# A change to a kernel

A Trainium2 kernel in raw Bass. Each change is traced through the code before it is run; then its result is given, and at the end why.

## The inputs

From the reference program:

~~~python
D_MODEL = 1024
BATCH = 1
SEQ = 512
DEPTH = 1
PLE_DIM = 256
EPS = 1e-6
RET_HEADS = 4
RET_QK_DIM = 256
RET_V_DIM = 512
RET_CHUNK = 128
RET_ROPE_BASE = 10000.0
DIL_GROUPS = ((128, 1), (512, 4), (2048, 16))
DIL_SLOTS = 8
DIL_HEAD_DIM = 64
DIL_BLOCK = 128
ROPE_THETA = 500000.0
ROPE_DIM = DIL_HEAD_DIM // 4
D_FF = 4 * D_MODEL
RET_QK_W = RET_HEADS * RET_QK_DIM
RET_V_W = RET_HEADS * RET_V_DIM
DIL_HEADS = len(DIL_GROUPS) * DIL_SLOTS
DIL_W = DIL_HEADS * DIL_HEAD_DIM
DIL_OUT_W = DIL_SLOTS * DIL_HEAD_DIM
SPLITS = (RET_QK_W, RET_QK_W, RET_V_W, RET_V_W, DIL_W, DIL_W, DIL_W, D_MODEL, D_MODEL)
IN_W = RET_QK_W * 2 + RET_V_W * 2 + DIL_W * 3 + D_MODEL * 2
DEPTH_2 = 2
GRID_W = 64
CTX_LEN = 256
N_MIXERS = 4
ROPE_BASE = 10000.0
NORM_EPS = 1e-6
NEG_INF = -1e30
Q_BLOCK = 128
NA_HEADS = 16
NA_HEAD_DIM = D_MODEL // NA_HEADS
NA_WIN_ROWS = 8
NA_WIN_COLS = 16
RW_HEAD = 64
RW_HEADS = D_MODEL // RW_HEAD
RW_DECAY_LORA = 64
RW_ICLR_LORA = 64
RW_GATE_LORA = 128
def setup_inputs(seed=0):
    out = dict(first_inputs(seed))
    for name, value in second_inputs(seed + 1).items():
        if name != "x":
            out[name + "_2"] = value
    return out
def setup_inputs(seed=0):
    import zlib
    import numpy as np
    out = dict(_drawn_inputs(seed))
    spreads = {}
    factors = {'b_gate': 8.0,
     'g_post_mix': 4.268,
     'g_pre_mlp': 4.537,
     'g_post_mlp': 5.379,
     'g_pre_ple': 8.0,
     'b_ple_gate': 8.0,
     'g_post_ple': 5.427,
     'norm1_g_2': 3.559,
     'norm2_g_2': 4.53,
     'ada_b_2': 5.082,
     'na_q_g_2': 8.0,
     'na_k_g_2': 8.0,
     'na_rpb_2': 8.0,
     'rw_w1_2': 8.0,
     'rw_w2_2': 8.0,
     'rw_a0_2': 3.246,
     'rw_a1_2': 3.929,
     'rw_a2_2': 3.831,
     'rw_k_k_2': 11.959,
     'rw_ln_g_2': 22.198,
     'rw_ln_b_2': 64.0}
    for name, (base, spread) in spreads.items():
        noise = np.random.default_rng([zlib.crc32(name.encode()), seed]).standard_normal(out[name].shape)
        drawn = base * np.exp(spread * noise) if base else spread * noise
        out[name] = jnp.asarray(drawn.astype(out[name].dtype))
    for name, factor in factors.items():
        out[name] = (out[name] * factor).astype(out[name].dtype)
    return out
~~~

## The kernel

This version passes the check below. Parts that the changes do not touch are left out, as marked.

~~~python
from contextlib import ExitStack
import numpy as np
import concourse.bass as bass
from concourse import mybir
F32 = mybir.dt.float32
BF16 = mybir.dt.bfloat16
I32 = mybir.dt.int32
U32 = mybir.dt.uint32
ALU = mybir.AluOpType
ACT = mybir.ActivationFunctionType
AX = mybir.AxisListType.X
P = 128
D = 1024
KD = D // P
SEQ = 512
LT = SEQ // P
CTX = 256
CT = CTX // P
NT = LT + CT
TOK = SEQ + CTX
# ... lines 21 to 41 left out
EXPERTS = 16
ROUTE_ROWS = 32
ROUTE_COLS = [2 * 128, 128]
CAP_L, CAP_C = 2 * SEQ // EXPERTS, 2 * CTX // EXPERTS
SLOTS = CAP_L + CAP_C
D_EXP = 1024
ROUTES = 4
RW_PAIRS = 8
CH = 64
RW_LEVELS = 6
RW_TILES = 2
# ... lines 53 to 57 left out
RING = 3
SLOT = KD * W
PIECE = D_EXP
PIECES = RING * SLOT // PIECE
# ... lines 62 to 67 left out
QW = D // QUARTERS
assert PIECES % GROUP == 0 and HALF == 2 * CAP_C
def constants():
# ... lines 71 to 114 left out
    for n in range(RW_LEVELS):
        half = 1 << n
# ... lines 117 to 127 left out
        self.number, self.bank, self.width = number, bank, width
        self.engine, self.count, self.before = engine, count, before
class JobPlan:
    def __init__(self):
        self.jobs, self.at, self.holder, self.taken = {}, 0, [None] * 8, {"act": 0, "dve": 0}
    def add(self, engine, *key, width=1, bank=None):
        if bank is None:
            if width == 2 and self.at % 2:
                self.at += 1
            bank = self.at % 8
            self.at += width
        before = [self.holder[bank + i] for i in range(width) if self.holder[bank + i]]
        self.taken[engine] += 1
        job = Job(len(self.jobs), bank, width, engine, self.taken[engine], before)
        for i in range(width):
            self.holder[bank + i] = job
        assert key not in self.jobs, key
        self.jobs[key] = job
# ... lines 146 to 150 left out
TILES = [NT, LT]
# ... lines 152 to 154 left out
NORMS = {"dil": LT, "mlp": LT, "ple": LT, "na": NT, "moe0": NT, "rw": NT, "moe1": LT}
# ... lines 156 to 160 left out
    plan = JobPlan()
# ... lines 162 to 259 left out
def plan_experts(plan, norm, l):
    norm(f"moe{l}")
# ... lines 262 to 266 left out
        plan.add("dve", "moe_slot_c", l)
    def gather(e, half):
# ... lines 269 to 280 stand in the diff
    gather(0, 1)
    for e in range(EXPERTS):
# ... lines 283 to 296 left out
        elif l == 0:
            turn_selection(e)
        route(e + 2)
        last = "dve" if e == EXPERTS - 1 else "act"
        plan.add(last, "moe_y", l, e, bank=2)
        if l == 0:
            plan.add(last, "moe_y_c", l, e, bank=3)
    for i, key in enumerate(scatter_keys(l)):
# ... lines 305 to 431 left out
        for half in range(2):
# ... lines 433 to 439 left out
        for part in range(4):
# ... lines 441 to 466 left out
COLUMNS = {}
# ... lines 468 to 470 left out
N_COLUMNS = sum(n for _, n in COLUMNS.values())
def build(nc, a, out, debug=None):
    plan = plan_jobs()
# ... lines 474 to 476 left out
    def sem(name):
        if name not in signals:
            signals[name] = nc.alloc_semaphore(name)
        return signals[name]
# ... lines 481 to 484 left out
    ident = sb("ident", P)
    ring_flat = ring[:, :, :].rearrange("p a b -> p (a b)")
    ones = sb("ones", P)
    cols = sb("cols", N_COLUMNS)
# ... lines 489 to 491 left out
    arena = sb("arena", ARENA)
    class Carve:
        def __init__(self, at=0):
            self.at = at
        def take(self, *shape, dt=F32):
            n = int(np.prod(shape))
            assert self.at + n <= ARENA, (self.at, n)
            v = arena[:, self.at:self.at + n]
            self.at += n
            if dt != F32:
                v = v.bitcast(dt)
            names = "abcd"[:len(shape)]
            if len(shape) > 1:
                v = v.rearrange(f"p ({' '.join(names)}) -> p {' '.join(names)}", **dict(zip(names[1:], shape[1:])))
            return v
    def col(name, k=0):
        at, _ = COLUMNS[name]
# ... lines 509 to 512 left out
    filled = sem("psum_filled")
# ... lines 514 to 516 left out
    def full(eng, *key):
        eng.wait_ge(filled, plan[key].number + 1)
        return bank(plan[key])
    def taken(eng, *key):
        eng.wait_ge(freed[plan[key].engine], plan[key].count)
    def free(ins, *key):
        done[plan[key].engine] += 1
        assert done[plan[key].engine] == plan[key].count, key
        ins.then_inc(freed[plan[key].engine], 1)
    done = {"act": 0, "dve": 0, "pe": 0}
    n_pieces = 2 * EXPERTS * EXPERT_PIECES
    piece_landed = [sem(f"piece_landed_{i}") for i in range(PIECES)]
# ... lines 529 to 544 left out
    part = m.at
# ... lines 546 to 602 left out
    na_v = Carve(na_at).take(LT, W)
    na_s, na_p = n.take(2, W), n.take(2, W)
    first_na, first_na_o = ([name for name, _, _ in loads].index(x) for x in ("na_proj", "na_o"))
# ... lines 606 to 617 left out
    def half_size(*shape):
        v = n.take(int(np.prod(shape)) // 2).bitcast(BF16)
        names = "abcd"[:len(shape)]
        return v.rearrange(f"p ({' '.join(names)}) -> p {' '.join(names)}", **dict(zip(names[1:], shape[1:])))
    n = Carve()
# ... lines 623 to 642 stand in the diff
    n = Carve(keep)
    affT, workT, sumT = n.take(SEQ), n.take(SEQ), n.take(SEQ)
    logit_t = n.take(2 * P)
    n = Carve(0)
    y_l, y_c = n.take(2, W), n.take(2, QW)
    moe_gate = n.take(2, D)
    y_gate, y_gate_c = n.take(W), n.take(QW)
    n = Carve()
    hT_rw = n.take(KD, TOK)
    xx = n.take(KD, TOK)
    xs = [n.take(KD, TOK), n.take(KD, TOK)]
    xn_rw = xs[1].rearrange("p k t -> p (k t)").rearrange("p (t d) -> p t d", d=D)
    lowT = n.take(TOK)
    staging = n.take(RW_STAGES, W)
    RW_IN, at = {}, 0
    for q in ("r", "g", "k", "v", "w0", "w1", "a0", "a1"):
        nt = LT if q in "rg" else NT
# ... lines 660 to 662 left out
    n = Carve()
# ... lines 664 to 695 left out
    x_dram = nc.dram_tensor("moe_x_dram", [TOK, D], F32).ap()
# ... lines 697 to 705 left out
    USES = list(NORMS)
    tiles_before = {u: sum(NORMS[x] for x in USES[:i]) for i, u in enumerate(USES)}
# ... lines 708 to 710 left out
    def norm_place(use, t):
        return tiles_before[use] + (NORM_ORDER[use].index(t) if use in NORM_ORDER else t) + 1
    def h_ready(eng, use, t):
# ... lines 714 to 716 left out
        elif use == "na" and t >= LT:
            eng.wait_ge(sem("ctx_landed"), 16)
        elif i <= len(POSTS):
            eng.wait_ge(sem("post_added"), (i - 1) * LT + t + 1)
        elif use == "moe0":
            eng.wait_ge(sem("na_added"), NT + t + 1)
        elif use == "rw":
            taken(eng, "moe_add", 0, EXPERTS - 1, *(("lat", t, 1) if t < LT else ("ctx", QUARTERS - 1, 0)))
        else:
            eng.wait_ge(sem("rw_added"), LT + t + 1)
# ... lines 727 to 734 stand in the diff
            for n in range(2):
                for t in range(LT if q == "r" else NT):
                    yield q, n, t, ("rw_proj", q, n, t)
# ... lines 738 to 750 left out
    low_slot = {q: [name for name, _, _ in loads].index(f"rw_low_{q}") % RING for q in "wa"}
# ... lines 752 to 759 left out
    first_rw, first_rw_o = ([name for name, _, _ in loads].index(x) for x in ("rw_proj", "rw_o"))
    @block.sync
    def _(sp):
        sp.dma_start(h[:, 0:LT, :], a["x"].rearrange("(t p) d -> p t d", p=P)).then_inc(sem("x_landed"), 16)
        sp.wait_ge(sem("const_landed"), 16 * 6)
        goes_on = 0
        def experts(l):
            n = n_pieces // 2
            full(sp, *(("na_o", 1, NT - 1) if l == 0 else ("rw_o", 1, LT - 1)))
            for i in range(l * n, (l + 1) * n):
# ... lines 770 to 778 stand in the diff
            if f >= 2:
                taken(sp, "na_score", (f - 1) * NT - 1)
            for hd in (2 * f, 2 * f + 1):
                for r in range(ROWS):
                    sp.dma_start(na_bias[hd % 4][16 * r:16 * r + 16, 0:3, :],
# ... lines 784 to 786 left out
        for i, (_, pieces, _) in enumerate(loads):
            if i == first_rw:
                experts(0)
            if first_rw <= i < first_rw + RING:
                full(sp, "moe_y_c", 0, EXPERTS - 1)
            elif i >= RING:
                last = loads[i - RING][2]
                if last:
                    full(sp, *last)
                else:
                    goes_on += 1
                    sp.wait_ge(used, goes_on)
            if i == first_rw_o:
                taken(sp, "rw_ot", RW_PAIRS - 1)
            for src, at, k, n in pieces:
                if first_na_o <= i < first_na_o + 2 and at:
                    taken(sp, *(("na_score", NA_UNITS - NT - 1) if i == first_na_o else ("na_out", NA_UNITS - 1)))
                    if i > first_na_o:
                        sp.wait_ge(sem("mod_stored"), 64 * ADA_JOBS[0] + 16 * ADA_JOBS[1])
                dst = ring[:, i % RING, at:at + k * n].rearrange("p (k n) -> p k n", n=n)
                sp.dma_start(dst, src).then_inc(landed[i % RING], 16)
# ... lines 808 to 810 left out
        for t in range(LT):
            taken(sp, "moe_add", 1, EXPERTS - 1, "lat", t, 1)
            sp.dma_start(out[t * P:(t + 1) * P, :], h[:, t, :]).then_inc(sem("out_stored"), 16)
        sp.wait_ge(sem("out_stored"), 16 * LT)
    slot_count, landed_at = [0] * RING, []
    for i, (_, pieces, _) in enumerate(loads):
# ... lines 817 to 819 left out
    def _(pool):
# ... lines 821 to 836 left out
        def load_bias(l, n):
            rows = ada_rows[l][n % len(ada_rows[l])]
            src = a["ada_b"][l, n * ADA_COLS[l]:(n + 1) * ADA_COLS[l]]
            if l == 0:
                for lo, part in ada_parts(l):
                    pool.dma_start(rows[lo:lo + 2, :], src[part].partition_broadcast(2)).then_inc(sem(f"ada_0_bias_landed_{n % 2}"), 16)
            else:
                pool.dma_start(rows, src.partition_broadcast(2)).then_inc(sem(f"ada_1_bias_landed_{n % len(ada_rows[l])}"), 16)
        def store_mod(l, n):
            ways = len(ada_rows[l])
            taken(pool, "ada", l, n)
            to, rows = mod_dram[l][:, n * ADA_COLS[l]:(n + 1) * ADA_COLS[l]], ada_rows[l][n % ways]
            if l == 0:
                for lo, part in ada_parts(l):
                    pool.dma_start(to[:, part], rows[lo:lo + 2, :]).then_inc(sem("mod_stored"), 16)
# ... lines 852 to 903 left out
        def experts(l):
            use = f"moe{l}"
            nt = TILES[l]
            h_ready(pool, use, nt - 1)
            if l == 0:
                nc.gpsimd.memset(router[:, :, :], 0.0).then_inc(sem("router_zeroed"), 1)
# ... lines 910 to 924 stand in the diff
                pool.dma_start(y_gate[n * HALF:(n + 1) * HALF, :], mod_dram[l, 0, 5 * D + n * W:5 * D + (n + 1) * W].partition_broadcast(HALF)
                               ).then_inc(sem("moe_gate_landed"), 16)
            for n in range(QUARTERS):
                pool.dma_start(y_gate_c[n * CAP_C:(n + 1) * CAP_C, :], mod_dram[l, 1, 5 * D + n * QW:5 * D + (n + 1) * QW].partition_broadcast(CAP_C)
# ... lines 929 to 939 stand in the diff
            taken(pool, "moe_y_c", 0, e)
            if e:
                pool.wait_ge(sem("moe_rows_added"), 32 * e)
            else:
                pool.wait_ge(sem("moe_y_zeroed"), 16 * LT // CT + 16)
            for ways, y, at in ((2, y_l, chosen_half), (QUARTERS, y_c, chosen_quarter)):
# ... lines 946 to 956 stand in the diff
            pool.dma_start(acc[:, t, :], y_dram[t * P:(t + 1) * P, :]).then_inc(sem(f"moe_sum_landed_{t}"), 16)
        squashed = 0
        uses = [0] * RW_STAGES
        for i, (q, n, t, key) in enumerate(spilled_jobs()):
# ... lines 961 to 965 left out
            pairs = slice(n * W // P, (n + 1) * W // P)
# ... lines 967 to 976 left out
        def load_pair(p, names, rows, signal):
            for q in names:
                pool.dma_start(RW_IN[q][p % 2], spill[q][p]
                               ).then_inc(sem(f"{signal}_{p % 2}"), 16)
            pool.dma_start(rw_rows[:, p % 2, rows], a["rw_rows"][rows, p * P:(p + 1) * P].partition_broadcast(P)
                           ).then_inc(sem(f"{signal}_{p % 2}"), 16)
# ... lines 983 to 995 left out
        def link(ins):
            pool_step[0] += 1
            ins.then_inc(sem("pool_step"), 1)
            pool.wait_ge(sem("pool_step"), pool_step[0])
# ... lines 1000 to 1014 left out
        def weigh_bonus(p):
# ... lines 1016 to 1024 left out
            for _ in range(2):
                link(G.tensor_tensor(w, w, across(k_a, LT), ALU.subtract))
            link(G.tensor_tensor(w, w, I["k"][:, 0:LT], ALU.mult))
            for _ in range(2):
# ... lines 1029 to 1041 left out
            if 1 <= p < RW_PAIRS - 1:
                pool.wait_ge(sem("rw_read_out"), p)
                load_late(p + 1)
# ... lines 1045 to 1050 stand in the diff
        act_step = [0]
        def link(ins):
            act_step[0] += 1
            ins.then_inc(sem("act_step"), 1)
            act.wait_ge(sem("act_step"), act_step[0])
        def norm_square(use, t):
            h_ready(act, use, t)
            A(norm_of[use][0][:, t, :], h[:, t, :], ACT.Square, accum_out=stats[:, t:t + 1]).then_inc(sem("norm_squared"), 1)
# ... lines 1059 to 1066 left out
        def norm_turned(use):
            _, dst = norm_of[use]
            nt = NORMS[use]
            if use in norm_mod:
                act.wait_ge(sem("modulation"), norm_mod[use][0] + 1)
                for s in range(1 if nt == LT else 2):
                    for k in range(KD):
                        scale, shift = modulation(use, s, k)
# ... lines 1075 to 1099 left out
        A(turns, ang, ACT.Sin, scale=0.5).then_inc(sem("angle_sin"), 1)
# ... lines 1101 to 1198 left out
        for i in range(NA_STEPS + 2):
# ... lines 1200 to 1207 left out
            if i >= 2:
                j = i - 2
                half, t = divmod(j, NT)
# ... lines 1211 to 1227 left out
        for i in range(NA_UNITS + 1):
# ... lines 1229 to 1236 left out
            if j >= 0:
# ... lines 1238 to 1241 left out
                free(A(na_ph[:, b, :, 0:nk], ps, ACT.Copy), "na_pt", j)
# ... lines 1243 to 1245 left out
                free(A(na_share[:, b, :], ps, ACT.Copy), "na_share", j)
        turn_mod(1)
        def experts(l):
            use = f"moe{l}"
            nt, m = TILES[l], SLOTS if l == 0 else CAP_L
# ... lines 1251 to 1264 stand in the diff
                for k in range(4):
                    for s in range(1 if l else 2):
                        lo, hi = (0, CAP_L) if s == 0 else (CAP_L, SLOTS)
                        scale, shift = modulation(use, s, 4 * half + k)
                        ins = A(x_chosen[:, b, 4 * half + k, lo:hi], ps[:, k, lo:hi], ACT.Identity, bias=shift, scale=scale)
                free(ins, "moe_gather", l, e, half)
                if half and l:
                    turn_selection(e)
            def turn_selection(e):
                ps = full(act, "moe_selt", l, e)[:, 0:nt * P]
                free(A(selT[:, e % 2, 0:nt * P], ps, ACT.Copy), "moe_selt", l, e)
            gather(0, 0)
            gather(0, 1)
            for e in range(EXPERTS):
# ... lines 1279 to 1287 left out
                free(A(hidT[:, :, 0:m], ps, ACT.Copy), "moe_ht", l, e)
# ... lines 1289 to 1293 left out
                    break
                taken(act, "moe_gates", l, e)
# ... lines 1296 to 1305 stand in the diff
        low_act = {"w": ACT.Tanh, "a": ACT.Copy, "g": ACT.Sigmoid}
        low_done = set()
        for i, (q, n, t, key) in enumerate(spilled_jobs()):
            if q[0] in "wag" and q[0] not in low_done:
                low_done.add(q[0])
                free(A(lowT, full(act, "rw_low", q[0])[:, 0:TOK], low_act[q[0]]), "rw_low", q[0])
# ... lines 1312 to 1318 left out
            free(A(dst, full(act, *key), ACT.Copy), *key)
# ... lines 1320 to 1358 left out
        for p in range(RW_PAIRS):
            goes_on = p + 1 < RW_PAIRS
            for g in range(RW_GROUPS):
                for lv in range(1, RW_LEVELS):
                    beside = rw_step_beside(p, g, lv)
                    for z in range(2):
                        ps = two_banks(full(act, "rw_m", p, g, z, lv), P).rearrange("p c (j s) -> p c j s", j=RW_TILES)
                        free(A(invT[z].rearrange("p j c s -> p c j s"), ps, ACT.Copy), "rw_m", p, g, z, lv)
                        if lv == RW_LEVELS - 1:
                            ps = two_banks(full(act, "rw_x", p, g, z, lv), W)[:, :, KEPT:KEPT + P].rearrange("p c (j s) -> p c j s", j=RW_TILES)
                            act.wait_ge(sem("rw_last_x_set"), 2)
                            half = slice(CH // 2 * z, CH // 2 * (z + 1))
# ... lines 1371 to 1400 left out
                for z in range(2):
                    tiles = tkT[z][:, RW_TILES * g:RW_TILES * (g + 1), :].rearrange("p j (c s) -> p c j s", c=2)
# ... lines 1403 to 1410 left out
    def _(dve):
        V = nc.vector
        dve_step = [0]
        def link(ins):
            dve_step[0] += 1
            ins.then_inc(sem("dve_step"), 1)
            dve.wait_ge(sem("dve_step"), dve_step[0])
        def norm_part(use, lo, hi):
            xn, _ = norm_of[use]
            dve.wait_ge(sem("norm_squared"), norm_place(use, hi - 1))
# ... lines 1421 to 1423 left out
            for t in range(lo, hi):
                V.tensor_scalar(xn[:, t, :], h[:, t, :], stats[:, t:t + 1], None, ALU.mult).then_inc(sem("normed"), 1)
        def post_add(use, t, std):
            F, _ = post_of[use]
# ... lines 1428 to 1449 left out
        def ada(l, n):
            ways = len(ada_rows[l])
            dve.wait_ge(sem(f"ada_{l}_bias_landed_{n % ways}"), (64, 16)[l] * (n // ways + 1))
# ... lines 1453 to 1608 left out
        for i in range(NA_STEPS):
# ... lines 1610 to 1619 left out
            V.tensor_tensor(x, x, rw_s[:, 16 + 8 * b:24 + 8 * b].unsqueeze(2).to_broadcast([P, 8, HD]), ALU.mult).then_inc(sem("na_normed"), 1)
# ... lines 1621 to 1677 left out
        for n in range(2):
            if n == 1:
                modulation_gain(1)
            for t in range(NT):
                i = n * NT + t
                ps = full(dve, "na_o", n, t)
                sl = slice(n * W, (n + 1) * W)
# ... lines 1685 to 1689 left out
                if n == 1:
                    norm_part("moe0", t, t + 1)
        def experts(l):
# ... lines 1693 to 1710 stand in the diff
            groups = tok // ROUTE_COLS[l]
            got = slice(0, ROUTE_ROWS * groups)
            ps = full(dve, "moe_logit_t", l)[got, 0:ROUTE_COLS[l]]
# ... lines 1714 to 1717 left out
            link(V.tensor_reduce(stats[:, 24:24 + nt].rearrange("p (j a) -> p j a", j=groups), ps, AX, ALU.max))
            most = stats[:, 24:24 + nt].unsqueeze(2).to_broadcast([P, nt, EXPERTS])
            free(V.tensor_tensor(by_group(logit[:, 0:nt]), ps, by_group(most), ALU.subtract), "moe_logit", l)
# ... lines 1721 to 1723 left out
            link(V.tensor_reduce(stats[:, 32:32 + nt], logit[:, 0:nt], AX, ALU.add))
            link(V.reciprocal(stats[:, 24:24 + nt], stats[:, 32:32 + nt]))
            V.tensor_tensor(aff[:, 0:nt], logit[:, 0:nt], stats[:, 24:24 + nt].unsqueeze(2).to_broadcast([P, nt, EXPERTS]),
                            ALU.mult).then_inc(sem("moe_affinity"), 1)
            E, C = slice(0, EXPERTS), slice(ROUTE_ROWS, ROUTE_ROWS + EXPERTS)
# ... lines 1729 to 1735 left out
            for n in range(CAP_L // 8):
                R = slice(0, rows) if n < CAP_C // 8 else E
# ... lines 1738 to 1741 left out
            R = slice(0, rows)
            link(V.tensor_scalar(workT[R, :], workT[R, :], 0.0, None, ALU.is_lt))
            link(V.tensor_tensor_scan(sumT[R, :], ones[R, 0:1].to_broadcast([rows, SEQ]), workT[R, :], 0.0, ALU.mult, ALU.add))
            link(V.tensor_tensor(sumT[R, :], sumT[R, :], workT[R, :], ALU.mult))
            V.tensor_scalar(sumT[R, :], sumT[R, :], -1.0, None, ALU.add).then_inc(sem("moe_numbered"), 1)
            for key, tiles in (("moe_slot", slice(0, LT)), ("moe_slot_c", slice(LT, nt)))[:len(streams)]:
                ps = full(dve, key, l)[:, 0:(tiles.stop - tiles.start) * EXPERTS]
                free(V.tensor_copy(slot[:, tiles].rearrange("p t e -> p (t e)"), ps), key, l)
                taken(dve, key, l)
# ... lines 1751 to 1774 stand in the diff
            def scatter(e):
                for kind, t, n in scatter_keys(l):
                    ps = full(dve, "moe_add", l, e, kind, t, n)
                    to = h if e == EXPERTS - 1 else acc
                    if kind == "lat":
# ... lines 1780 to 1784 left out
                    elif e == EXPERTS - 1:
# ... lines 1786 to 1791 left out
            silus = len(streams) + 1
            select(0)
            rest = aff[:, 0:nt]
            for part in range(3):
                ins = V.tensor_copy(aff_part[:, 0:nt, :, part], rest)
                if part < 2:
# ... lines 1798 to 1810 stand in the diff
                before = (l * EXPERTS * 3 if l else 0) + e * silus
                for n in range(2):
# ... lines 1813 to 1815 left out
                    free(V.tensor_tensor(x, ps[HALF:P, :], x, ALU.mult), "moe_up", l, e, n)
                if l == 0:
# ... lines 1818 to 1829 stand in the diff
                    taken(dve, "moe_add", l, EXPERTS - 2, "lat", t, 1)
                else:
                    dve.wait_ge(sem(f"moe_sum_landed_{t}"), 16)
                link(V.tensor_tensor(acc[:, t, :], acc[:, t, :], moe_gate[:, int(t >= LT), :], ALU.mult))
                V.tensor_tensor(h[:, t, :], h[:, t, :], acc[:, t, :], ALU.add).then_inc(sem("moe_added"), 1)
            e = EXPERTS - 1
# ... lines 1836 to 1842 stand in the diff
        norm_part("rw", LT, NT)
        def mix(i, q, k, hi):
# ... lines 1845 to 1847 left out
        def sum_neighbours(k, lo, hi):
# ... lines 1849 to 1851 left out
            link(V.scalar_tensor_tensor(xx[:, k, lo:hi], xx[:, k, lo:hi], 0.5, hT_rw[:, k, lo:hi], ALU.mult, ALU.subtract))
        order = "rkvwag"
        for k in range(KD):
            taken(dve, "turn", "rw", 0, k)
            sum_neighbours(k, 0, SEQ)
            mix(0, "r", k, SEQ)
        taken(dve, "turn", "rw", 1, KD - 1)
        every = slice(0, KD)
        sum_neighbours(every, SEQ, TOK)
# ... lines 1861 to 1868 left out
        for i, (q, n, t, key) in enumerate(spilled_jobs()):
# ... lines 1870 to 1883 left out
        def unit_keys(p, part):
# ... lines 1885 to 1890 left out
            elif part == 3:
                V.tensor_reduce(rw_s[:, 0:12], heads(e_pos), AX, ALU.add).then_inc(sem("rw_kk_squared"), 1)
# ... lines 1893 to 1897 left out
        def scale(p, kind, z):
            I, _ = pair(p)
# ... lines 1900 to 1903 left out
            by = {"R": I["r"], "K": kk, "B": e_pos, "T": e_pos}[kind]
# ... lines 1905 to 1908 left out
            V.tensor_tensor(to, to, by, ALU.mult).then_inc(sem("rw_scaled"), 1)
        scaled = [0]
        def sum_bonus(p):
            dve.wait_ge(sem("rw_bonus_weighed"), p + 1)
            V.tensor_reduce(bonus[:, p % 2, :], heads(yd[0]), AX, ALU.add).then_inc(sem("rw_bonus_ready"), 1)
# ... lines 1914 to 1946 left out
        def group_start(p, g):
# ... lines 1948 to 1951 left out
            lat = RW_TILES * g >= CT
# ... lines 1953 to 2021 left out
        for part in range(1, 5):
# ... lines 2023 to 2026 left out
        for p in range(RW_PAIRS):
            for g in range(RW_GROUPS):
                group_start(p, g)
                for lv in range(1, RW_LEVELS):
# ... lines 2031 to 2040 left out
                    for z in range(0 if last else 2):
                        ps = two_banks(full(dve, "rw_join", p, g, z, lv), W)[:, :, KEPT:KEPT + CH].rearrange("p h (j a b) -> p j h a b", j=RW_TILES, b=1 << lv)
                        T = halves(inv[z], lv, z)
# ... lines 2044 to 2060 left out
        for part in range(1, 7):
# ... lines 2062 to 2077 left out
    def _(pe):
        mm, turn = nc.tensor.matmul, nc.tensor.transpose
# ... lines 2080 to 2086 left out
        def open_(*key):
            for before in plan[key].before:
                pe.wait_ge(freed[before.engine], before.count)
            return bank(plan[key])
        def close(ins, *key):
            assert done["pe"] == plan[key].number, (key, done["pe"], plan[key].number)
            done["pe"] += 1
            ins.then_inc(filled, 1)
        def product(key, lhs, rhs, nk, ncol=W, first=True):
# ... lines 2096 to 2099 left out
        def norm(use):
            xn, _ = norm_of[use]
            for s, tiles in enumerate((range(LT), range(LT, NT))[:1 + (NORMS[use] == NT)]):
                for k in range(KD):
                    ps = open_("turn", use, s, k)
                    for t in tiles:
                        pe.wait_ge(sem("normed"), norm_place(use, t))
# ... lines 2107 to 2109 left out
        def turned(use, k, x, s=0):
# ... lines 2111 to 2294 left out
        for i in range(NA_STEPS + 2):
            if i < NA_STEPS:
                half, t = divmod(i, NT)
# ... lines 2298 to 2365 left out
        def experts(l):
# ... lines 2367 to 2372 left out
            for k in range(KD):
                taken(pe, "turn", use, int(nt == NT), k)
# ... lines 2375 to 2381 left out
            for at in range(n // P):
                ins = turn(ps[:, at * rows:(at + 1) * rows], logit_t[0:rows, at * P:(at + 1) * P], ident[0:rows, 0:rows])
            close(ins, "moe_logit", l)
            ps = open_("moe_afft", l)
            pe.wait_ge(sem("moe_affinity"), l + 1)
            for t in range(nt):
                row, at = (0, t * P) if t < LT else (ROUTE_ROWS, (t - LT) * P)
                ins = mm(ps[row:row + EXPERTS, at:at + P], aff[:, t, :], ident[:, :], start=True, stop=True)
            close(ins, "moe_afft", l)
            pe.wait_ge(sem("moe_numbered"), l + 1)
            for key, row, tiles in (("moe_slot", 0, LT), ("moe_slot_c", ROUTE_ROWS, nt - LT))[:2 - l]:
                ps, rows = open_(key, l), slice(row, row + EXPERTS)
                for t in range(tiles):
                    ins = turn(ps[:, t * EXPERTS:(t + 1) * EXPERTS], sumT[rows, t * P:(t + 1) * P], ident[rows, rows])
# ... lines 2396 to 2422 stand in the diff
                return lat, ctx
            def turn_selection(e):
                ps = open_("moe_selt", l, e)
                for copies in copies_of(e):
                    for t in range(nt):
                        for rows, slots, tiles in copies:
                            if t in tiles:
# ... lines 2430 to 2436 stand in the diff
                    pe.wait_ge(sem("moe_aff_split"), l + 1)
                for s, copies in enumerate(copies_of(e)):
                    for rows, slots, tiles in copies:
                        for t in tiles:
                            ins = mm(ps[rows, cols * s:cols * (s + 1)], sel[e % 2][:, t, slots], aff_part[:, t, e, 0:cols],
                                     start=(t == tiles[0]), stop=(t == tiles[-1]))
                close(ins, "moe_gates", l, e)
            def scatter(e, part):
                b = e % 2
                mine = [key for i, key in enumerate(scatter_keys(l)) if part is None or scatter_group(l, i) == part]
                if mine[0] == ("lat", 0, 0):
                    taken(pe, "moe_selt", l, e)
                    taken(pe, *(("moe_y", l, e) if l else ("moe_y_c", l, e)))
                for kind, t, n in mine:
                    if kind == "lat":
                        rows = slice(n * HALF, (n + 1) * HALF)
                        ins = mm(open_("moe_add", l, e, kind, t, n), selT[rows, b, t * P:(t + 1) * P], y_l[rows, b, :], start=True, stop=True)
# ... lines 2454 to 2456 left out
                for t in range(LT, NT):
                    for key in own:
                        rows, to = slice(key[1] * CAP_C, (key[1] + 1) * CAP_C), slice((t - LT) * QW, (t - LT + 1) * QW)
# ... lines 2460 to 2462 left out
            def land(i):
                pe.wait_ge(piece_landed[i % PIECES], 16 * (i // PIECES + 1))
# ... lines 2465 to 2491 left out
            def down(e, g):
                no = (l * EXPERTS + e) * EXPERT_GROUPS + UP_GROUPS + g
                if g == 0:
                    open_("moe_y", l, e)
                ks = range(GROUP * g, GROUP * (g + 1))
                for k in ks:
                    w = land(no * GROUP + k - ks[0])
                    for n in range(2):
                        ps = bank(plan["moe_y", l, e])[n * HALF:(n + 1) * HALF, :]
                        ins = mm(ps, hidT[:, k, 0:CAP_L], w[:, n * W:(n + 1) * W], start=(k == 0), stop=(k == KD - 1))
                if g == DOWN_GROUPS - 1:
                    close(ins, "moe_y", l, e)
                if l == 0:
                    ps = open_("moe_y_c", l, e) if g == 0 else bank(plan["moe_y_c", l, e])
                    for k in ks:
                        w = piece(no * GROUP + k - ks[0])
                        for j in range(QUARTERS):
                            ins = mm(ps[j * CAP_C:(j + 1) * CAP_C, 0:QW], hidT[:, k, CAP_L:SLOTS], w[:, j * QW:(j + 1) * QW], start=(k == 0), stop=(k == KD - 1))
                    if g == DOWN_GROUPS - 1:
# ... lines 2511 to 2522 stand in the diff
                taken(pe, "moe_gather", l, e, 1)
                for g in range(UP_GROUPS):
# ... lines 2525 to 2531 left out
                for k in range(KD):
                    ins = turn(ps[:, k, 0:CAP_L], s1[HALF:P, k * P:(k + 1) * P], ident[HALF:P, HALF:P])
                if l == 0:
                    for k in range(4):
                        for n in range(2):
                            rows = slice(HALF + n * CAP_C, HALF + (n + 1) * CAP_C)
                            ins = turn(ps[:, 4 * n + k, CAP_L:SLOTS], s1_c[rows, k * P:(k + 1) * P], ident[rows, rows])
                close(ins, "moe_ht", l, e)
                if e + 1 < EXPERTS:
# ... lines 2541 to 2547 stand in the diff
                    down(e, g)
            scatter(EXPERTS - 1, None)
# ... lines 2550 to 2653 left out
        def products(p, g):
            lat = RW_TILES * g >= CT
# ... lines 2656 to 2706 left out
        for p in range(RW_PAIRS):
            late_landed(pe, p)
            taken(pe, "rw_side", p, "T", 1)
            for g in range(RW_GROUPS):
                products(p, g)
                for lv in range(1, RW_LEVELS):
                    beside = rw_step_beside(p, g, lv)
                    for z in range(2):
# ... lines 2715 to 2720 left out
                        for n in range(RW_TILES):
                            for hd, c, to, rows in quadrants:
                                j = n if hd == 0 else RW_TILES - 1 - n
                                at = KEPT + CH * (j - hd)
                                T = inv[z][rows, j].rearrange("p h s -> p (h s)")
# ... lines 2726 to 2733 left out
                    for z in range(2 if lv < RW_LEVELS - 1 else 0):
# ... lines 2735 to 2737 left out
                        X = xl[z].rearrange("p c j s -> p (c j s)")
# ... lines 2739 to 2820 left out
~~~

## The check

Each version is built for the chip and then run in the instruction-level simulator with its race detector on. The run must end, and the outputs must be finite and agree with the reference within bounds. A version can fail by a data race, a semaphore race, a deadlock, NaN or inf, wrong values, a read of memory that it has not written, or a refusal by the build. The simulator fills memory that was never written with NaN and refuses most reads of bytes that still belong to an earlier tile.

## Change 1, to the kernel above

~~~diff
--- before.py
+++ after.py
@@ -269,12 +269,11 @@
         plan.add("act", "moe_gather", l, e, half, bank=(3, 7 if l == 0 else 1)[half])
         if half and l:
             turn_selection(e)
-            plan.add("dve", "moe_gates", l, e, bank=0)
     def turn_selection(e):
         plan.add("act", "moe_selt", l, e, width=2, bank=6)
     def route(e):
-        if l == 0 and e < EXPERTS:
-            plan.add("dve", "moe_gates", l, e, bank=6)
+        if e < EXPERTS:
+            plan.add("dve", "moe_gates", l, e, bank=0 if l else 6)
     route(0)
     route(1)
     gather(0, 0)
@@ -623,20 +622,20 @@
     xn_moe = n.take(NT, D)
     hT_moe = n.take(KD, TOK)
     x_rows = [Carve(n.at + b * D).take(D) for b in range(2)]
-    x_part = [half_size(NT, D) for _ in range(3)]
+    n.take(2, D)
     router = n.take(KD, ROUTE_ROWS)
     logit, aff = n.take(NT, EXPERTS), n.take(NT, EXPERTS)
     aff_part = half_size(NT, EXPERTS, 6)
     ident_b = half_size(P)
     top8, slot, slot_no = n.take(8), n.take(NT, EXPERTS), n.take(CAP_L + 3)
     row_of, half_of, quarter_of = (slot_no[:, CAP_L + i:CAP_L + i + 1] for i in range(3))
-    gates = n.take(2, 2)
     chosen = n.take(ROUTES, 2, 2)
     chosen_row, chosen_half, chosen_quarter = (n.take(ROUTES, dt=U32) for _ in range(3))
     sel = [half_size(NT, SLOTS) for _ in range(2)]
     x_chosen = n.take(2, KD, SLOTS)
     hidT = n.take(KD, SLOTS)
-    keep = n.at
+    keep = 4 * KD * TOK
+    n = Carve(keep)
     selT = n.take(2, TOK)
     s1, s1_c = n.take(D), n.take(W)
     acc = hT_moe.rearrange("p k t -> p (k t)").rearrange("p (t d) -> p t d", d=D)
@@ -727,8 +726,8 @@
     def ada_parts(l):
         n = ADA_COLS[l] // ADA_WAYS
         return [(P // ADA_WAYS * j, slice(j * n, (j + 1) * n)) for j in range(ADA_WAYS)]
-    def gate_of(l, e, s):
-        return gates[:, e % 2, s:s + 1] if l else chosen[:, e % ROUTES, s, 0:1]
+    def gate_of(e, s):
+        return chosen[:, e % ROUTES, s, 0:1]
     strip0 = [int(np.clip(16 * j - 8, 0, GRID - STRIP)) for j in range(BLOCKS)]
     def spilled_jobs():
         for q in "rkv":
@@ -770,9 +769,9 @@
                 if i >= l * n + PIECES and i % GROUP == 0:
                     group_free(sp, (i - PIECES) // GROUP)
                 sp.dma_start(piece(i), expert_piece(a, i)).then_inc(piece_landed[i % PIECES], 16)
-                if i == PIECES - 1:
-                    for t in range(NT):
-                        sp.wait_ge(sem("normed"), tiles_before["moe0"] + t + 1)
+                if i == l * n + PIECES - 1:
+                    for t in range(TILES[l]):
+                        sp.wait_ge(sem("normed"), tiles_before[f"moe{l}"] + t + 1)
                         sp.dma_start(x_dram[t * P:(t + 1) * P, :], xn_moe[:, t, :]).then_inc(sem("moe_x_stored"), 16)
         def load_rpb(f):
             sp.wait_ge(sem("strip_stored"), 16 * 48)
@@ -910,15 +909,8 @@
                 pool.wait_ge(sem("router_zeroed"), 1)
             pool.dma_start(router[:, :, 0:EXPERTS], a["moe_router"][l].rearrange("(k p) e -> p k e", p=P)).then_inc(sem("moe_landed"), 16)
             pool.dma_start(slot_no, a["slot_no"]).then_inc(sem("moe_landed"), 16)
-            if l:
-                pool.wait_ge(sem("moe_affinity"), l + 1)
-                for t in range(nt):
-                    pool.wait_ge(sem("moe_part_1"), t + 1)
-                    nc.gpsimd.tensor_tensor(xn_moe[:, t, :], xn_moe[:, t, :], x_part[1][:, t, :], ALU.subtract).then_inc(sem("moe_last_rest"), 1)
-                pool.wait_ge(sem("moe_part_2"), nt)
-            else:
-                full(pool, "turn", use, 1, KD - 1)
-                pool.wait_ge(sem("moe_x_stored"), 16 * NT)
+            full(pool, "turn", use, int(nt == NT), KD - 1)
+            pool.wait_ge(sem("moe_x_stored"), 16 * (l * NT + nt))
             for s in range(2):
                 pool.dma_start(moe_gate[:, s, :], mod_dram[l, s, 5 * D:6 * D].partition_broadcast(P)).then_inc(sem("moe_gate_landed"), 16)
             for n in range(2):
@@ -929,11 +921,12 @@
                                ).then_inc(sem("moe_gate_landed"), 16)
         def by_token(ap):
             return bass.IndirectOffsetOnAxis(ap=ap, axis=0)
-        def fetch_rows(e):
-            pool.wait_ge(sem("moe_indexed"), e + 1)
+        def fetch_rows(l, e):
+            m = CAP_L if l else SLOTS
+            pool.wait_ge(sem("moe_indexed"), l * EXPERTS + e + 1)
             if e >= 2:
-                full(pool, "moe_gather", 0, e - 2, 1)
-            pool.indirect_dma_start(x_rows[e % 2][0:SLOTS, :], None, x_dram, by_token(chosen_row[0:SLOTS, e % ROUTES:e % ROUTES + 1])
+                full(pool, "moe_gather", l, e - 2, 1)
+            pool.indirect_dma_start(x_rows[e % 2][0:m, :], None, x_dram, by_token(chosen_row[0:m, e % ROUTES:e % ROUTES + 1])
                                     ).then_inc(sem(f"moe_rows_landed_{e % 2}"), 16)
         def add_rows(e):
             taken(pool, "moe_y", 0, e)
@@ -946,11 +939,11 @@
                 pool.indirect_dma_start(y_dram.rearrange("t (n d) -> (t n) d", n=ways), by_token(at[:, e % ROUTES:e % ROUTES + 1]),
                                         y[:, e % 2, :], None, compute_op=ALU.add).then_inc(sem("moe_rows_added"), 16)
         experts(0)
-        fetch_rows(0)
-        fetch_rows(1)
+        fetch_rows(0, 0)
+        fetch_rows(0, 1)
         for e in range(EXPERTS - 1):
             if e + 2 < EXPERTS:
-                fetch_rows(e + 2)
+                fetch_rows(0, e + 2)
             add_rows(e)
         pool.wait_ge(sem("moe_rows_added"), 32 * (EXPERTS - 1))
         for t in range(NT):
@@ -1045,6 +1038,8 @@
         taken(pool, "rw_ot", RW_PAIRS - 1)
         pool.dma_start(rw_gate, mod_dram[1, 0, 2 * D:3 * D].partition_broadcast(P)).then_inc(sem("rw_gate_landed"), 16)
         experts(1)
+        for e in range(EXPERTS):
+            fetch_rows(1, e)
     @block.scalar
     def _(act):
         A = nc.scalar.activation
@@ -1251,14 +1246,8 @@
             norm_tiles(use, *((t, t + 1) for t in range(nt)))
             norm_turned(use)
             A(ident_b, ident[:, :], ACT.Copy).then_inc(sem("moe_ident"), 1)
-            for t in range(nt if l else 0):
-                act.wait_ge(sem("moe_rest"), t + 1)
-                A(x_part[1][:, t, :], xn_moe[:, t, :], ACT.Copy).then_inc(sem("moe_part_1"), 1)
             act.wait_ge(sem("moe_logit_less_max"), l + 1)
             A(logit, logit, ACT.Exp).then_inc(sem("moe_exp"), 1)
-            for t in range(nt if l else 0):
-                act.wait_ge(sem("moe_last_rest"), t + 1)
-                A(x_part[2][:, t, :], xn_moe[:, t, :], ACT.Copy).then_inc(sem("moe_part_2"), 1)
             def gather(e, half):
                 b = e % 2
                 ps = full(act, "moe_gather", l, e, half).rearrange("p (k s) -> p k s", k=4)
@@ -1296,10 +1285,10 @@
                 if l == 0 and e >= 2:
                     act.wait_ge(sem("moe_rows_added"), 32 * (e - 1))
                 ps = full(act, "moe_y", l, e)
-                free(A(y_l[:, e % 2, :], ps, ACT.Copy, scale=gate_of(l, e, 0)), "moe_y", l, e)
+                free(A(y_l[:, e % 2, :], ps, ACT.Copy, scale=gate_of(e, 0)), "moe_y", l, e)
                 if l == 0:
                     ps = full(act, "moe_y_c", l, e)[:, 0:QW]
-                    free(A(y_c[:, e % 2, :], ps, ACT.Copy, scale=gate_of(l, e, 1)), "moe_y_c", l, e)
+                    free(A(y_c[:, e % 2, :], ps, ACT.Copy, scale=gate_of(e, 1)), "moe_y_c", l, e)
         experts(0)
         norm_tiles("rw", (0, LT), (LT, NT))
         norm_turned("rw")
@@ -1693,18 +1682,9 @@
             nt, tok = TILES[l], TILES[l] * P
             streams = [(0, SEQ, CAP_L)] + ([(SEQ, TOK, CAP_C)] if l == 0 else [])
             use, rows = f"moe{l}", 3 * EXPERTS if l == 0 else EXPERTS
-            if l:
-                for t in range(nt):
-                    dve.wait_ge(sem("normed"), tiles_before[use] + t + 1)
-                    ins = V.tensor_copy(x_part[0][:, t, :], xn_moe[:, t, :])
-                link(ins)
-                full(dve, "turn", use, int(nt == NT), KD - 1)
-                for t in range(nt):
-                    V.tensor_tensor(xn_moe[:, t, :], xn_moe[:, t, :], x_part[0][:, t, :], ALU.subtract).then_inc(sem("moe_rest"), 1)
-            else:
-                V.memset(aff_part[:, :, :, 5], 0.0)
-                for t in range(nt):
-                    V.memset(aff_part[:, t, :, 4], float(t * P))
+            V.memset(aff_part[:, :, :, 5], 0.0)
+            for t in range(nt):
+                V.memset(aff_part[:, t, :, 4], float(t * P))
             V.memset(sel[0], 0.0)
             V.memset(sel[1], 0.0)
             V.memset(workT[0:rows, :], -1.0)
@@ -1751,24 +1731,26 @@
             dve.wait_ge(sem("moe_landed"), 32 * (l + 1))
             def select(e):
                 if e >= 2:
-                    full(dve, "moe_gates", l, e - 2)
+                    full(dve, "moe_selt" if l else "moe_gates", l, e - 2)
                 for t in range(nt):
                     lo, cap = (0, CAP_L) if t < LT else (CAP_L, CAP_C)
                     ins = V.tensor_scalar(sel[e % 2][:, t, lo:lo + cap], slot_no[:, 0:cap], slot[:, t, e:e + 1], None, ALU.is_equal)
                 ins.then_inc(sem("moe_selected"), 1)
             def gathered(e):
                 ps = full(dve, "moe_gates", l, e)
-                if l:
-                    free(V.tensor_reduce(gates[:, e % 2, 0:1], ps[:, 0:3], AX, ALU.add), "moe_gates", l, e)
-                    return
-                b = e % ROUTES
-                if e >= ROUTES:
+                b, ways = e % ROUTES, len(streams)
+                if e >= ROUTES and l:
+                    taken(dve, "moe_y", l, e - ROUTES)
+                elif e >= ROUTES:
                     dve.wait_ge(sem("moe_rows_added"), 32 * (e - ROUTES + 1))
-                free(V.tensor_reduce(chosen[:, b].rearrange("p s x -> p (s x)"), ps[:, 0:12].rearrange("p (g x) -> p g x", x=3), AX, ALU.add),
-                     "moe_gates", l, e)
+                free(V.tensor_reduce(chosen[:, b, 0:ways].rearrange("p s x -> p (s x)"), ps[:, 0:6 * ways].rearrange("p (g x) -> p g x", x=3),
+                                     AX, ALU.add), "moe_gates", l, e)
                 taken(dve, "moe_gates", l, e)
                 lat, ctx = (chosen[:, b, s, 1:2] for s in range(2))
-                V.tensor_copy(chosen_row[0:CAP_L, b:b + 1], lat[0:CAP_L])
+                ins = V.tensor_copy(chosen_row[0:CAP_L, b:b + 1], lat[0:CAP_L])
+                if l:
+                    ins.then_inc(sem("moe_indexed"), 1)
+                    return
                 V.tensor_copy(chosen_row[CAP_L:SLOTS, b:b + 1], ctx[CAP_L:SLOTS])
                 V.tensor_scalar(chosen_half[:, b:b + 1], lat, 2.0, half_of, ALU.mult, ALU.add)
                 V.tensor_scalar(chosen_quarter[:, b:b + 1], ctx, float(QUARTERS), quarter_of, ALU.mult, ALU.add).then_inc(sem("moe_indexed"), 1)
@@ -1798,13 +1780,11 @@
                     link(ins)
                     link(V.tensor_tensor(logit[:, 0:nt], rest, aff_part[:, 0:nt, :, part], ALU.subtract))
                     rest = logit[:, 0:nt]
-            if l == 0:
-                ins = V.tensor_copy(aff_part[:, :, :, 3], row_of.unsqueeze(2).to_broadcast([P, NT, EXPERTS]))
+            ins = V.tensor_copy(aff_part[:, :, :, 3], row_of.unsqueeze(2).to_broadcast([P, NT, EXPERTS]))
             ins.then_inc(sem("moe_aff_split"), 1)
             select(1)
             gathered(0)
-            if l == 0:
-                gathered(1)
+            gathered(1)
             for e in range(EXPERTS):
                 if l and e >= 1:
                     scatter(e - 1)
@@ -1818,12 +1798,9 @@
                     dve.wait_ge(sem("moe_silu"), before + 3)
                     ps = full(dve, "moe_up_c", l, e)
                     free(V.tensor_tensor(s1_c[HALF:P, :], ps[HALF:P, :], s1_c[HALF:P, :], ALU.mult), "moe_up_c", l, e)
-                if l and e + 1 < EXPERTS:
-                    gathered(e + 1)
                 if e + 2 < EXPERTS:
                     select(e + 2)
-                    if l == 0:
-                        gathered(e + 2)
+                    gathered(e + 2)
             dve.wait_ge(sem("moe_gate_landed"), 128 * (l + 1))
             for t in range(nt):
                 if l:
@@ -1836,7 +1813,7 @@
             for s, (key, n, y, by) in enumerate((("moe_y", W, y_l, y_gate), ("moe_y_c", QW, y_c, y_gate_c))[:len(streams)]):
                 taken(dve, "moe_gates", l, e)
                 ps = full(dve, key, l, e)[:, 0:n]
-                free(V.scalar_tensor_tensor(y[:, e % 2, :], ps, gate_of(l, e, s), by, ALU.mult, ALU.mult), key, l, e)
+                free(V.scalar_tensor_tensor(y[:, e % 2, :], ps, gate_of(e, s), by, ALU.mult, ALU.mult), key, l, e)
             scatter(e)
         experts(0)
         norm_part("rw", 0, LT)
@@ -2396,27 +2373,14 @@
                 close(ins, key, l)
             def gather(e, half):
                 b = e % 2
-                if l == 0:
-                    pe.wait_ge(sem(f"moe_rows_landed_{b}"), 16 * (e // 2 + 1))
-                    ps = open_("moe_gather", l, e, half).rearrange("p (k s) -> p k s", k=4)
-                    for k in range(4):
-                        d = slice((4 * half + k) * P, (4 * half + k + 1) * P)
-                        ins = turn(ps[:, k, 0:SLOTS], x_rows[b][0:SLOTS, d], ident[0:SLOTS, 0:SLOTS])
-                    close(ins, "moe_gather", l, e, half)
-                    return
-                pe.wait_ge(sem("moe_selected"), l * EXPERTS + e + 1)
+                pe.wait_ge(sem(f"moe_rows_landed_{b}"), 16 * (l * EXPERTS // 2 + e // 2 + 1))
                 ps = open_("moe_gather", l, e, half).rearrange("p (k s) -> p k s", k=4)
                 for k in range(4):
                     d = slice((4 * half + k) * P, (4 * half + k + 1) * P)
-                    for tiles, slots in ((range(LT), slice(0, CAP_L)), (range(LT, nt), slice(CAP_L, SLOTS))):
-                        for t in tiles:
-                            for part in range(3):
-                                ins = mm(ps[:, k, slots], x_part[part][:, t, d], sel[b][:, t, slots],
-                                         start=(t == tiles[0] and part == 0), stop=(t == tiles[-1] and part == 2))
+                    ins = turn(ps[:, k, 0:m], x_rows[b][0:m, d], ident[0:m, 0:m])
                 close(ins, "moe_gather", l, e, half)
-                if half:
+                if half and l:
                     turn_selection(e)
-                    route(e)
             def copies_of(e):
                 lat = [(slice(r, r + HALF), slice(0, CAP_L), range(LT)) for r in range(0, P, HALF)]
                 ctx = [(slice(r, r + CAP_C), slice(CAP_L, SLOTS), range(LT, nt)) for r in range(0, P, CAP_C)] if l == 0 else []
@@ -2430,7 +2394,7 @@
                                 ins = mm(ps[rows, t * P:(t + 1) * P], sel[e % 2][:, t, slots], ident_b, start=True, stop=True)
                 close(ins, "moe_selt", l, e)
             def route(e):
-                cols = 3 if l else 6
+                cols = 6
                 pe.wait_ge(sem("moe_selected"), l * EXPERTS + e + 1)
                 ps = open_("moe_gates", l, e)
                 if e == 0:
@@ -2511,12 +2475,9 @@
                         close(ins, "moe_y_c", l, e)
                 if g < DOWN_GROUPS - 1:
                     ins.then_inc(group_used, 1)
-            if l:
-                pe.wait_ge(sem("moe_part_2"), nt)
-            else:
-                pe.wait_ge(sem("moe_ident"), 1)
-                route(0)
-                route(1)
+            pe.wait_ge(sem("moe_ident"), l + 1)
+            route(0)
+            route(1)
             gather(0, 0)
             gather(0, 1)
             for e in range(EXPERTS):
@@ -2541,7 +2502,7 @@
                     gather(e + 1, 1)
                 elif l == 0:
                     turn_selection(e)
-                if l == 0 and e + 2 < EXPERTS:
+                if e + 2 < EXPERTS:
                     route(e + 2)
                 taken(pe, "moe_ht", l, e)
                 for g in range(DOWN_GROUPS):
~~~

### Trace

1. Hunks in order.
- Plan: `moe_gates` for l=1 moves from after `gather(e,1)` to `route(e)`, bank 0; l=0 keeps bank 6.
- Carve: `x_part` (9216 words) becomes `n.take(2, D)`; `gates` goes; `keep` is fixed at `4 * KD * TOK`.
- `gate_of` always reads `chosen`.
- sync: `x_dram` is stored in both layers; `moe_x_stored` rises.
- gpsimd: the part subtraction goes; waits are on `turn` and `moe_x_stored`; `fetch_rows(l, e)` runs 16 times after `experts(1)`.
- scalar: part copies and their semaphores go.
- vector: `aff_part` columns 3 to 5 are filled in both layers; `select`, `gathered` and their order change.
- tensor: gather is a transpose of `x_rows`; `route` has 6 columns and runs two experts ahead.

2. Layout in fp32 words. `xn_moe` 0..6144, `hT_moe` ..12288, `x_rows` ..14336, router ..14592, logit and aff ..14784, `aff_part` ..15072, `ident_b` ..15136, top8 and slot ..15240, `slot_no` ..15307, chosen ..15323, three index arrays ..15335, `sel` ..15911, `x_chosen` ..17447, `hidT` ..18215. `keep` is 24576, above 18215, so `selT` (..26112), `s1`, `s1_c` (..27648) overlap nothing live. Old `keep` was 25387, so the arena total shrinks.

3. Does the new layout collide with RW buffers while layer 0 ends? `xn_rw` is `xs[1]`, 18432..24576. `norm_square("rw", t)` writes it while the last scatter may still read `selT`. `selT` starts exactly at 24576, and `hidT` ends at 18215. `xs[0]` (12288..18432) covers sel, chosen, hidT, but `mix` follows `taken(dve, "turn", "rw", 0, k)`, and the PE issues that turn after its last down and scatter. `lowT` (24576..25344) now overlaps `selT`; its write needs `full(act, "rw_low", ...)`, a PE job after the scatter. Closed.

4. Entering layer 0 and layer 1 at the new addresses. The Pool router writes follow `h_ready(pool, use, nt - 1)`. DVE memsets follow its own adds of the last projection, whose PE jobs come after the earlier readers. In layer 1 the router's padding columns are not zeroed, but that was so before; the bytes there were written by `xs[0]`. The RW pair carve is left out.

5. `x_dram`. With l=1 the condition is `i == n + 11` (PIECES = 3*4096/1024 = 12). It waits on `tiles_before["moe1"] + t + 1`, t=0..3, and stores four tiles. `normed` for moe1 needs `rw_added`, and no sp load from this piece stream feeds that, so no cycle. Pool waits 16*(6+4)=160, all ten stores, so partial DMA counts cannot satisfy it (the Trainium skill, DMA: Bandwidth & Descriptors, says only the full count means landed). `moe_gate` and `y_gate` loads over `xn_moe` come after it and after `full(pool, "turn", use, 0, KD - 1)`. Layer 0 fetches ended before the layer 0 gathers, far earlier. Closed.

6. Fetch counts. Layer 0 gives each of `moe_rows_landed_0/1` eight increments, 128. Layer 1, e=0: PE waits 16*(8+0+1)=144; e=7: 16*(8+3+1)=192; e=15: 16*16=256. Buffer reuse: `fetch_rows(1, e)` waits `full(pool, "moe_gather", 1, e-2, 1)`, which also means the previous transfer on that semaphore landed. `moe_indexed` reaches 16 in layer 0; wait 16+e+1 matches one increment per `gathered`. Layer 1 returns after the `chosen_row` copy, which carries the increment.

7. Route data for l=1. `copies_of` gives lat copies at rows 0..64 and 64..128, ctx empty. The PE writes columns 0:6 on all 128 partitions. The reduce reads `ps[:, 0:6]` as two groups into `chosen[:, b, 0:1]` flattened to 2: shapes agree. Column 3 is `row_of`, 4 is t*128 up to 384, 5 is 0; these are exact in bf16. `row_of` is covered by `dve.wait_ge(sem("moe_landed"), 32 * (l + 1))`. The index is in 0..511, inside the rows stored.

8. Transpose operands: `x_rows[b][0:64, d]` with `ident[0:64, 0:64]` gives [128, 64] in `ps[:, k, 0:64]`; act reads lo..hi = 0..64. The name `m` in the tensor function must be set in the omitted lines 2367-2372; the printed lines cannot show it. The outer `m` is a `Carve`, so this would fail the build if unset; the up matmuls (omitted) need the same width.

9. Plan order against engine order, l=1. PE: route(0), route(1), gather(0,0), gather(0,1) with selt(0), then per e: up (with scatter(e-1) between its groups), gather(e+1,0), ht, gather(e+1,1) with selt(e+1), route(e+2), down. The plan calls route(0), route(1), the gathers, and `route(e + 2)` before `moe_y`, so it matches. DVE frees: gates 0, gates 1, then scatter(e-1), up(e), gates(e+2). In the plan gates(e+2) stands after up(e), before the next adds; gates(e+1) stood in that interval before. Act: gather, selt, ht, `moe_y` are unchanged.

10. Is there a slot cycle? Trip e=0: DVE `select(2)` waits `full moe_selt(1,0)`; the PE reaches that after gather(0,1), needing fetch 0, needing `gathered(0)`, already done before the loop. PE opens gates 1 on bank 0 after gates 0 is freed; `gathered(0)` frees it. Trip e=7: PE gather(8) needs `moe_indexed` 25, given by `gathered(8)` in trip 6. PE route(9) needs selected 26, given by DVE after up(7) is freed, and up(7) precedes route(9) on the PE. DVE `gathered(9)` waits `taken moe_y(1,5)`; DVE has already finished scatter(6), for which the PE required `moe_y(1,6)`. Trip e=13: select(15) waits selt(13), done in trip 12. Trips 14 and 15 select nothing. No cycle.

11. Does `select(e+2)` overwrite `sel[e % 2]` while the PE reads it? Layer 1 reads it in route(e), PE trip e-2, then in selt(e), trip e-1. Waiting for the later, selt, covers both, since matmuls complete in program order (the Trainium skill, TensorE: Matmul & The Clock Gate). Layer 0's wait is unchanged.

12. `chosen` reuse over four slots: `gathered(e)` waits `taken moe_y(1, e-4)`. That act copy read `gate_of(e-4, 0)`, and its input required the rows fetched through `chosen_row` column b. Both readers have ended. For e=15 DVE waits `taken moe_gates(1,15)` before its scale. Act waits `taken moe_gates` before its own.

13. Removed semaphores `moe_rest`, `moe_part_1`, `moe_last_rest`, `moe_part_2` lose every printed increment and wait. PE's new `moe_ident` wait is l+1, one increment per layer, and covers `ident_b`.

14. Weighing: no printed line gives a fault. The riskiest access is the fetch over reused index columns and rows, closed by `taken(dve, "moe_y", l, e - ROUTES)` and `full(pool, "moe_gather", l, e - 2, 1)`. The remaining doubts are the unseen `m` and RW carves. The forecast is a pass.

Verdict before the run: it passes the check (chance of passing: 84 in 100).

### Result

The version passed the check. It also gave the right result on a Trainium2 chip.

## Why change 1 passed

A near version failed with a data race:

~~~text
RaceCondition: Single-core race (core 0)
WRITE(arena) without proper synchronization with prior op READ(arena) which is PE instruction #7587, but this WRITE is only synchronized with PE instructions through #7586.
Prior Instruction I-24330 :  PE Matmult wait:S[psum_freed_act]>=506 out=[dt.float32@bank2_set+512:[[1024, 128], [1, 512]]] in=[dt.float32@arena_set+512:[[32768, 64], [1, 512]], dt.float32@arena_set+19111:[[32768, 64], [1, 128]]] start_tensor_calc=True stop_tensor_calc=True tile_size=(64, 128) tile_position=(0, 0)  update:S[psum_filled]++1
[cut]
~~~

From that version to this one:

~~~diff
--- before.py
+++ after.py
@@ -635,5 +635,6 @@
     x_chosen = n.take(2, KD, SLOTS)
     hidT = n.take(KD, SLOTS)
-    keep = n.at
+    keep = 4 * KD * TOK
+    n = Carve(keep)
     selT = n.take(2, TOK)
     s1, s1_c = n.take(D), n.take(W)
~~~

The easiest break was the new position of `selT`. Dropping `x_part` and `gates` moves the end of `hidT` from word 25387 to 18215. With `keep = n.at`, `selT` would occupy 18215..19751 and overlap `xs[1]`, which is also `xn_rw`, at 18432..24576.

The near version's message fits this. Its read at `arena_set+19111` is 18215 + 768 + 128: `selT` with b=1, t=1. The other operand, at 512, is `y_l[:, 1, :]`. This is the last expert's scatter for latent tile 1, first half, in layer 0.

The write is not named. It is likely the scalar engine's `Square` into `xn_rw` tile 0, words 18432..19456. For tile 0, `h_ready` waits on `"moe_add", 0, EXPERTS - 1` with `("lat", t, 1)`. That covers the product just before, matching "only synchronized with PE instructions through #7586". The product for tile 1 still reads `selT`.

`keep = 4 * KD * TOK` is 24576, exactly where `xn_rw` ends, so that write cannot touch `selT`. `lowT` does share words with `selT`, but its copy waits for `rw_low`, which the PE fills after the scatter. Before the change the large `x_part` kept `selT` at 25387, clear of `xn_rw`.

The rule comes from the code's offsets and the message.

The trace in hindsight. The forecast was right. Step 3 decided it: it asked whether the `rw` norm writes `xn_rw` while the last scatter reads `selT`, and closed this on the start at 24576. Recounting 18215, 24576, 25387 and 27648, the semaphore values 144, 192, 256, 160, 25 and 26, and the reuse distances gives the same numbers. Step 14 named the indexed fetch as the riskiest access; the near run shows that the `selT` placement was the sharper one. Step 8 left `m` in the tensor function open, and the pass settles that it is usable. Steps 3 and 4 left the RW pair carve unseen, and step 9 rested partly on plan and `up` lines left out; the pass settles these for the simulator's check, and the chip run gave the right result.

To carry over. When removing a buffer shifts later ones in a hand-carved arena, recompute which next-phase buffers now overlap them, and check whether the next phase's first writes wait for the last reader or only for one tile's product.
